# A change to a kernel

A Trainium2 kernel in raw Bass. Each change is traced through the code before it is run; then its result is given, and at the end why.

## The inputs

From the reference program:

~~~python
D_MODEL = 1024
BATCH = 1
SEQ = 1024
DEPTH = 2
N_MIXERS = 2
EXPAND = 2
D_INNER = EXPAND * D_MODEL
POOL_WINDOWS = (2, 4, 8, 16)
N_POOL_GROUPS = len(POOL_WINDOWS)
POOL_GROUP_DIM = D_INNER // N_POOL_GROUPS
SB_HEADS = 16
SB_QK_DIM = 64
SB_V_DIM = D_INNER // SB_HEADS
SB_QK_WIDTH = SB_HEADS * SB_QK_DIM
Q_BLOCK = 128
RMS_EPS = 1e-6
N_POOL_LAYERS = (DEPTH + 1) // 2
N_SB_LAYERS = DEPTH // 2
DEPTH_2 = 1
CHUNK = 64
N_MIXERS_2 = 3
N_LAYERS_A = len(range(0, DEPTH_2, N_MIXERS_2))
N_LAYERS_B = len(range(1, DEPTH_2, N_MIXERS_2))
N_LAYERS_C = len(range(2, DEPTH_2, N_MIXERS_2))
D_FF = 4 * D_MODEL
CONV_W = 4
GDN_DK = 128
GDN_DV = 128
GDN_HEADS = D_MODEL // GDN_DK
GDN_QK = GDN_HEADS * GDN_DK
GDN_V = GDN_HEADS * GDN_DV
GDN_CONV_CH = 2 * GDN_QK + GDN_V
GDN_IN = GDN_CONV_CH + GDN_V + 2 * GDN_HEADS
S5_GROUP = 16
S5_GROUPS = D_MODEL // S5_GROUP
S5_STATE = 64
M2_INNER = 2 * D_MODEL
M2_HEAD_DIM = 64
M2_HEADS = M2_INNER // M2_HEAD_DIM
M2_GROUPS = 8
def setup_inputs(seed=0):
    out = dict(first_inputs(seed))
    for name, value in second_inputs(seed + 1).items():
        if name != "x":
            out[name + "_2"] = value
    return out
def setup_inputs(seed=0):
    import zlib
    import numpy as np
    out = dict(_drawn_inputs(seed))
    spreads = {}
    factors = {'pool_scale': 4.441,
     'norm_mix_g_2': 3.075,
     'norm_mlp_g_2': 11.326,
     'gdn_o_norm_g_2': 17.82,
     'final_norm_g_2': 7.672}
    for name, (base, spread) in spreads.items():
        noise = np.random.default_rng([zlib.crc32(name.encode()), seed]).standard_normal(out[name].shape)
        drawn = base * np.exp(spread * noise) if base else spread * noise
        out[name] = __import__('jax').numpy.asarray(drawn.astype(out[name].dtype))
    for name, factor in factors.items():
        out[name] = (out[name] * factor).astype(out[name].dtype)
    return out
~~~

## The kernel

This version passes the check below. Parts that the changes do not touch are left out, as marked.

~~~python
import concourse.bass as bass
from concourse import mybir
from concourse.alu_op_type import AluOpType as ALU
from contextlib import ExitStack, contextmanager
import numpy as np
F32, F32R = mybir.dt.float32, mybir.dt.float32r
ACT = mybir.ActivationFunctionType
P = 128
S, D, DI = 1024, 1024, 2048
HALF = 512
KC, TT = D // P, S // P
GROUPS, WINDOWS = 4, (2, 4, 8, 16)
PAD = max(WINDOWS)
EPS = 1e-6
class Tally:
    def __init__(self, start=0):
        self.base, self.n, self.turn, self.per = start, 0, None, 0
    def add(self, k=1):
        self.n += k
        return self.value()
    def value(self, ahead=0):
        v = self.base + self.n + ahead
        assert v > 0 or self.turn is None
        return v if self.turn is None else self.turn * self.per + v
# ... lines 25 to 28 left out
def turns(engine, count, per_turn):
    with engine.Fori(0, count) as i:
        for tally, per in per_turn:
            assert tally.turn is None and tally.n == 0 or tally.turn is None
            tally.base, tally.n, tally.turn, tally.per = tally.base + tally.n, 0, i, per
        yield i
        for tally, per in per_turn:
            assert tally.n == per, (tally.n, per)
    for tally, per in per_turn:
        tally.base, tally.n, tally.turn, tally.per = tally.base + per * count, 0, None, 0
SB_HEADS, SB_QK = 16, 64
HEADS, TAPS, LEVELS = 8, 4, 7
LEVEL0, BLK = 4, 16
LN_EXP = 'natural_log_exp_and_others'
def build(nc, t, out):
    ctx = ExitStack()
    with ctx:
        at = [16640]
        def place(name, shape, dt=F32, offset=None):
            size = int(np.prod(shape[1:])) * 4
            if offset is None:
                offset = at[0]
                at[0] += (size + 31) // 32 * 32
            assert offset + size <= 229344, (name, offset + size)
            return nc.alloc_sbuf_tensor_at(name, shape, dt, offset=offset)
        def sem(name):
            return ctx.enter_context(nc.semaphore(name))
# ... lines 56 to 58 left out
        inv = place("inv_rms", [P, S])
        gains = place("norm_gains", [P, 6, KC])
        ident = place("identity", [P, P])
        mean_of = place("mean_matrix", [P, P])
        eps_col = place("eps_column", [P, 3])
        A_hi = place("state_a_hi", [P, KC, S], F32R)
        A_lo = place("state_a_lo", [P, KC, S], F32R)
        free0 = at[0]
# ... lines 67 to 79 left out
        squares = [nc.alloc_sbuf_tensor_at(f"squares_{s}", [P, S], F32, offset=free0 + KC * S * 4 + s * S * 4) for s in range(2)]
        at[0] = free0
# ... lines 82 to 92 left out
        beta = [place(f"beta_{c}", [P, HALF]) for c in range(4)]
# ... lines 94 to 97 left out
        at[0] = free0
        hacc_o = place("stream_again", [P, KC, S])
        B_hi, B_lo = place("state_b_hi", [P, KC, S], F32R), place("state_b_lo", [P, KC, S], F32R)
        y_stage = [place(f"mixed_staged_{s}", [P, S]) for s in range(2)]
        squares_o = [place(f"squares_o_{s}", [P, S]) for s in range(2)]
# ... lines 103 to 110 left out
        at[0] = free0
        y_g = place("delta_mixed", [P, HEADS, S])
        kT, qT, qn, k_next = (place(n, [P, S]) for n in ("k_conv", "q_or_v_conv", "q_normed", "k_normed_next"))
        qn, k_next = (x[:, :].rearrange("p (c n) -> p c n", n=P) for x in (qn, k_next))
        vT = qT
        xc = place("conv_in", [P, TAPS - 1 + S])
        gT = place("delta_gate", [P, S])
        kn, qd, Gb = (place(n, [P, TT, P]) for n in ("k_normed", "q_decayed", "log_decay_row"))
        vn, kd, Dm, QD, NT, X, XT, oT = (place(n, [P, TT, P]) for n in
            ("v_by_token", "k_to_chunk_end", "decay_matrix", "qk_decayed", "system_T", "inverse", "inverse_T", "o_T"))
# ... lines 121 to 127 stand in the diff
        outer = place("inverse_blocks_outer", [TT * P // BLK, BLK * BLK // 4])
        neg_low = place("minus_strict_lower", [TT * P // BLK, BLK, BLK])
        abT = nc.alloc_sbuf_tensor_at("ab_T", [64, S], F32, offset=X.manual_sbuf_range[0])
        gT8 = nc.alloc_sbuf_tensor_at("g_T", [8, S], F32, offset=XT.manual_sbuf_range[0])
# ... lines 132 to 137 stand in the diff
        last_row = place("last_row_ones", [P, P])
        g_dram = nc.dram_tensor("log_decay_dram", (HEADS, S), F32).ap()
        nb_dram = nc.dram_tensor("system_blocks_dram", (P // BLK, TT, BLK, BLK), F32).ap()
        xb_dram = nc.dram_tensor("inverse_blocks_dram", (P // BLK, TT, BLK, BLK), F32).ap()
        stream_dram = nc.dram_tensor("stream_dram", (P, KC, S), F32).ap()
        y_dram = nc.dram_tensor("mixed_dram", (P, 2 * KC, S), F32).ap()
        psum = ctx.enter_context(nc.psum_tensor("banks", [P, 8, HALF], F32))
        weights_landed = [sem(f"weights_landed_{s}") for s in range(2)]
        weights_hi, weights_lo = sem("weights_hi_done"), sem("weights_lo_done")
        bank_full, bank_free = sem("bank_full"), sem("bank_free")
        consts_landed, consts_made, dve_step = sem("consts_landed"), sem("consts_made"), sem("dve_step")
        x_landed = [sem(f"x_landed_{j}") for j in range(4)]
        stream_done, state_hi, state_lo, square_done = sem("stream_done"), sem("state_hi"), sem("state_lo"), sem("square_done")
        norm_pe, norm_dve, norm_act = sem("norm_pe"), sem("norm_dve"), sem("norm_act")
        gate_in, gate_silu = sem("gate_in"), sem("gate_silu")
        pooled_in, pooled_hi_done, pooled_lo_done = sem("pooled_in"), sem("pooled_hi_done"), sem("pooled_lo_done")
        y_in, y_hi_done, y_lo_done = sem("y_in"), sem("y_hi_done"), sem("y_lo_done")
        out_stored, stream_saved = sem("out_stored"), sem("stream_saved")
        stream_back = [sem(f"stream_back_{s}") for s in range(2)]
        y_early_back = sem("y_early_back")
        logits_made, logits_taken, stick_masked, stick_scanned = sem("logits_made"), sem("logits_taken"), sem("stick_masked"), sem("stick_scanned")
        a_made, a_turned, a_hi_done, a_lo_done = sem("a_made"), sem("a_turned"), sem("a_hi_done"), sem("a_lo_done")
        values_done, o_taken, ones_set, pool_step, qk_first = sem("values_done"), sem("o_taken"), sem("ones_set"), sem("pool_step"), sem("qk_first")
        staged_in, qk_hi_done, qk_lo_done, v_hi_done, v_lo_done = sem("staged_in"), sem("qk_hi_done"), sem("qk_lo_done"), sem("v_hi_done"), sem("v_lo_done")
# ... lines 162 to 169 stand in the diff
        d_pe, d_dve, d_act = sem("delta_products"), sem("delta_vector"), sem("delta_scalar")
# ... lines 171 to 177 stand in the diff
        blocks_saved, blocks_back, inverse_saved, x_blocks = sem("blocks_saved"), sem("blocks_back"), sem("inverse_saved"), sem("x_blocks")
        block_step, row_asked = sem("block_step"), sem("row_asked")
        p_pe, p_dve, p_act, p_pool = sem("prep_products"), sem("prep_vector"), sem("prep_scalar"), sem("prep_masked")
        row_landed, silu_in, silu_done, conv_step = sem("row_landed"), sem("silu_in"), sem("silu_done"), sem("conv_step")
        pre_pe, pre_dve, pre_act, pre_pool, g_saved = sem("pre_products"), sem("pre_vector"), sem("pre_scalar"), sem("pre_pool"), sem("g_saved")
        c_consts, rescaled, relu_in, relu_hi, relu_lo = sem("delta_consts_landed"), sem("rescaled"), sem("relu_in"), sem("relu_hi"), sem("relu_lo")
        yg_hi, yg_lo = sem("delta_y_hi"), sem("delta_y_lo")
# ... lines 185 to 195 left out
        class Events:
# ... lines 197 to 208 left out
            def did(self, name, ins):
                kind = 0 if (self.mine, 0) in EVENTS and name in EVENTS[self.mine, 0][1] else 1
                s, names = EVENTS[self.mine, kind]
                assert names[self.next[kind] % len(names)] == name, (name, names[self.next[kind] % len(names)])
                self.next[kind] += 1
# ... lines 214 to 220 stand in the diff
        def out_triples(hop):
            return [(x // OUT_K, x % OUT_K) for x in range(8 * OUT_K) if OUT_AT + x * OUT_HOPS // (8 * OUT_K) == hop]
# ... lines 223 to 243 left out
        def _(sp):
# ... lines 245 to 256 left out
            def load(src, k, asked=None):
                slot = tile.fixed % 2
                sp.wait_ge(weights_lo, tile.value(1))
                if asked:
# ... lines 261 to 274 stand in the diff
                sp.wait_ge(weights_lo, tile.value(1))
                both = raw[slot][:, :].rearrange("p (k n) -> p k n", k=KC)
                sp.dma_start(both[:, :, 0:SB_QK], w_in1[:, :, bass.ds(h * SB_QK, SB_QK)]).then_inc(weights_landed[slot], 16)
                sp.dma_start(both[:, :, SB_QK:P], w_in1[:, :, bass.ds(h * SB_QK + QK, SB_QK)]).then_inc(weights_landed[slot], 16)
# ... lines 279 to 355 left out
            sp.wait_ge(ab_landed, 48)
# ... lines 357 to 372 stand in the diff
            sp.dma_start(g_dram, GT8[:, :, :].rearrange("h c n -> h (c n)")).then_inc(g_saved, 16)
            sp.wait_ge(g_saved, 16)
            ev = Events(sp, "sp")
            def load_row(e):
                sp.dma_start(Gb[:, :, :].rearrange("p c n -> p (c n)"), g_dram[bass.ds(e, 1), :].rearrange("a n -> (a n)").partition_broadcast(P)).then_inc(row_landed, 16)
# ... lines 378 to 387 left out
            def place_blocks():
# ... lines 389 to 391 left out
                for b in range(NB):
                    r = slice(b * BLK, b * BLK + BLK)
                    sp.dma_start(X[r, :, r], xb_dram[b].rearrange("c r n -> r c n"), allow_slow_non_contiguous=True).then_inc(x_blocks, 16)
            load(w_in2[:, :, D + P:D + 2 * P], KC)
            load(w_in2[:, :, P:2 * P], KC)
# ... lines 397 to 402 stand in the diff
                sp.sem_inc(row_asked, 1)
                load_row(e + 1)
            with turns(sp, HEADS - 2, [(tile, 4), (nbs, 16 * NB), (xbs, 16)]) as e:
# ... lines 406 to 450 left out
        def _(pool):
# ... lines 452 to 457 left out
            pool.affine_select(out=ident[:, :], in_=ident[:, :], compare_op=ALU.not_equal, fill=1.0, base=0,
                               pattern=[[-1, P]], channel_multiplier=1).then_inc(consts_made, 1)
# ... lines 460 to 464 left out
            pool.affine_select(out=steps_on[:, :, :], in_=steps_on[:, :, :], compare_op=ALU.is_ge, fill=0.0, base=0,
                               pattern=[[1, GROUPS], [-1, 4]], channel_multiplier=0).then_inc(consts_made, 1)
            for g, w in enumerate(WINDOWS):
# ... lines 468 to 473 stand in the diff
                for c in range(KC - 1):
# ... lines 475 to 527 left out
            with turns(pool, H2, [(z_r, 2 * NS), (sc_r, 2 * NS), (gt_r, 2), (pst, 16)]):
                for b in range(2):
                    slots(b, 2, NS)
# ... lines 531 to 554 stand in the diff
            def decay_matrix(f):
                pool.wait_ge(row_landed, rw.add(16))
                pool.sem_inc(mask_begun, 1)
                ev.did("dsub", pool.tensor_tensor(Dm[:, :, :], Gb[:, :, :], per_chunk(Gn, f), ALU.subtract))
                ev.wait("pool", "dsub")
                pool.sem_inc(mask_begun, 1)
                ev.did("maskD", pool.affine_select(out=Dm[:, :, :], in_=Dm[:, :, :], compare_op=ALU.is_ge, fill=-1e5, base=0,
                                                   pattern=[[0, TT], [1, P]], channel_multiplier=-1))
# ... lines 563 to 612 left out
        def _(pe):
# ... lines 614 to 616 left out
            def gemm(kc, cols, rhs, ready=None):
# ... lines 618 to 620 left out
                for m in range(cols):
                    for h in range(2):
# ... lines 623 to 625 left out
                        for k in range(kc):
                            if ready and m == h == 0:
                                ready()
                            at = (k * cols + m) * P
# ... lines 630 to 635 left out
            def norm(squares=squares):
                for k in range(KC):
                    pe.wait_ge(square_done, sq.add())
# ... lines 639 to 653 stand in the diff
                    pe.wait_ge(x_landed[c // 2], 16)
                for kh in range(2):
                    bank = half.fixed % 4
                    pe.wait_ge(bank_free, half.value(1))
# ... lines 658 to 699 left out
            def gemm_part(part_tile, h, k0, k1, rhs, end=KC):
                slot, bank = part_tile % 2, half.fixed % 2
                if k0 == 0:
                    if h == 0:
                        pe.wait_ge(weights_lo, tile.value(3))
                        tile.add()
                    pe.wait_ge(bank_free, half.value(3))
                for k in range(k0, k1):
                    hi, lo = rhs(k, slice(h * HALF, h * HALF + HALF))
                    whi, wlo = w_hi[slot][:, k * P:k * P + P], w_lo[slot][:, k * P:k * P + P]
                    pe.matmul(psum[:, bank, :], whi, hi, start=(k == 0), stop=False)
                    pe.matmul(psum[:, bank, :], whi, lo, start=False, stop=False)
                    last = pe.matmul(psum[:, bank, :], wlo, hi, start=False, stop=(k == end - 1))
                if k1 == end:
                    half.add()
                    last.then_inc(bank_full, 1)
# ... lines 716 to 806 left out
            Bs = lambda k, c: (B_hi[:, k, c], B_lo[:, k, c])
            for grp in range(2):
                pe.wait_ge(y_split_lo, ysp.add(8))
# ... lines 810 to 833 stand in the diff
                if kind == "last":
# ... lines 835 to 854 left out
            def scores_k(h):
                ev.wait("dve", "NT0" if h else "kn")
                for c in range(4 * h, 4 * h + 4):
                    last = pe.matmul(psum[:, 7, (c % 4) * P:(c % 4) * P + P], k_next[:, c, :], k_next[:, c, :], start=True, stop=True)
                ev.did(f"scores_k{h}", last)
# ... lines 860 to 889 left out
            def head(kind):
# ... lines 891 to 958 left out
                else:
# ... lines 960 to 966 left out
                    fill()
                    ev.wait("act", "oln")
                    assert at_hop[0] == HOPS
# ... lines 970 to 983 stand in the diff
                head("full")
            ev.head = HEADS - 1
            v_silu[0] = 4 * HEADS - 1
# ... lines 987 to 1031 left out
        def _(act):
# ... lines 1033 to 1035 left out
            def split_weights(done):
                slot = tile.fixed % 2
                tile.add()
                act.wait_ge(weights_landed[slot], landed[slot].add(16))
                if done is not None:
                    act.wait_ge(bank_full, done)
                act.activation(w_hi[slot][:, :], raw[slot][:, :], ACT.Copy).then_inc(weights_hi, 1)
            def root(dst, mean, which):
                act.activation(dst, mean, ACT.Ln, bias=eps_col[:, which:which + 1]).then_inc(norm_act, 1)
                act.wait_ge(norm_act, nd.add())
                act.activation(dst, dst, ACT.Exp, scale=-0.5).then_inc(norm_act, 1)
                nd.add()
            two_banks = lambda b: psum[:, b:b + 2, :].rearrange("p b n -> p (b n)")
            def finish(g, hacc=hacc, squares=squares):
                act.wait_ge(stream_done, sdone.add())
                act.preload_act_table_set(LN_EXP)
                for k in range(KC):
                    if g is not None:
                        act.activation(A_hi[:, k, :], hacc[:, k, :], ACT.Copy, scale=gains[:, g, k:k + 1]).then_inc(state_hi, 1)
                    if k >= 2:
                        act.wait_ge(norm_pe, npe.value(k - 1))
# ... lines 1057 to 1078 stand in the diff
            finish(0)
            halves.add(16)
# ... lines 1081 to 1180 left out
            act.wait_ge(bank_full, halves.value())
            slots(1, 0, NS, project=False, last=True)
            yb = [Tally(), Tally()]
            with turns(act, 4, [(tile, 2), (landed[0], 16), (landed[1], 16), (halves, 4), (yb[0], 16), (yb[1], 16)]) as i:
                for m in range(2):
                    split_weights(halves.value())
# ... lines 1187 to 1206 stand in the diff
                sdn.add()
                if convolved:
                    act.wait_ge(conv_done, cd_in.add())
# ... lines 1210 to 1225 stand in the diff
                return act.activation(dst, src, ACT.Copy)
            flat = lambda x: x[:, :, :].rearrange("p c n -> p (c n)")
# ... lines 1228 to 1248 left out
            def head(kind):
# ... lines 1250 to 1304 left out
                ev.did("oln", act.activation(flat(vn), bl(6), ACT.Ln, bias=eps_col[:, 0:1], scale=float(D // P)))
                ev.wait("act", "oln")
                ev.did("ors", act.activation(flat(vn), flat(vn), ACT.Exp, scale=-0.5))
# ... lines 1308 to 1317 stand in the diff
            silu(vT, True)
            act.preload_act_table_set(LN_EXP)
            with turns(act, HEADS - 1, [(tile, 4), (landed[0], 32), (landed[1], 32), (halves, 8), (sl_in, 1), (cd_in, 3), (sdn, 4)]) as e:
# ... lines 1321 to 1374 left out
        def _(dve):
# ... lines 1376 to 1379 left out
            def chain(ins):
                ins.then_inc(dve_step, 1)
                dve.wait_ge(dve_step, step.add())
            def split_weights():
                slot = tile.fixed % 2
                dve.wait_ge(weights_hi, tile.add())
                dve.tensor_tensor(w_lo[slot][:, :], raw[slot][:, :], w_hi[slot][:, :].bitcast(F32), ALU.subtract).then_inc(weights_lo, 1)
            def take():
                bank = half.fixed % 4
                dve.wait_ge(bank_full, half.add())
                return psum[:, bank, :]
# ... lines 1391 to 1598 left out
            slots(0, 2, NS)
# ... lines 1600 to 1634 stand in the diff
                assert PRE[name] == pre[0], name
                ins.then_inc(pre_dve, 1)
            def after(name):
                dve.wait_ge(pre_dve, PRE[name])
# ... lines 1639 to 1650 stand in the diff
            dve.wait_ge(c_consts, 16 * 7)
# ... lines 1652 to 1660 stand in the diff
            after("g")
            did("G", dve.tensor_tensor_scan(GT8[:, :, :].rearrange("h c n -> h (c n)"), reset[:, :, :].rearrange("h c n -> h (c n)"), gT8[:, :], 0.0, ALU.mult, ALU.add))
            cst = Tally()
            def evac(h):
                src = take2()
                dve.tensor_tensor(xc[:, TAPS - 1 + h * HALF:TAPS - 1 + (h + 1) * HALF], src, inv[:, h * HALF:(h + 1) * HALF], ALU.mult).then_inc(bank_free, 1)
            def tap(dst, i, which, done=conv_done):
                w = conv_w[:, i, which]
                if i == 0:
                    dve.wait_ge(bank_free, half.value(4))
                    dve.tensor_scalar(dst[:, :], xc[:, 0:S], w, None, ALU.mult).then_inc(conv_step, 1)
                else:
                    dve.wait_ge(conv_step, cst.value())
                    ins = dve.scalar_tensor_tensor(out=dst[:, :], in0=xc[:, i:i + S], scalar=w, in1=dst[:, :], op0=ALU.mult, op1=ALU.add)
# ... lines 1675 to 1693 stand in the diff
            did("dl", dve.tensor_tensor(kdec_s[:, :, :], glast[:, :, :], Gn[:, :, :], ALU.subtract))
# ... lines 1695 to 1700 stand in the diff
            bl = lambda b: psum[:, b:b + 2, :].rearrange("p b n -> p (b n)")
            b3 = lambda b: psum[:, b:b + 2, :].rearrange("p b (c n) -> p (b c) n", n=P)
            one = lambda i: slice(i, i + 1) if isinstance(i, int) else bass.ds(i, 1)
# ... lines 1704 to 1718 left out
                ev.did("kdec", dve.tensor_tensor(kd[:, :, :], b3(2), per_chunk(kdec_s, f), ALU.mult))
# ... lines 1720 to 1741 left out
            def head(kind, e):
# ... lines 1743 to 1822 left out
                ev.did("y1", dve.tensor_tensor(flat(oT), flat(oT), flat(vn), ALU.mult))
# ... lines 1824 to 1838 stand in the diff
                tap(vT, i, slice(2 * HEADS, 2 * HEADS + 1))
            dve.wait_ge(conv_done, 3)
            split_weights()
            k_to_end(0)
# ... lines 1843 to 1849 stand in the diff
            for e, kind in ((HEADS - 2, "last_gate"), (HEADS - 1, "last")):
# ... lines 1851 to 1942 left out
~~~

## The check

Each version is built for the chip and then run in the instruction-level simulator with its race detector on. The run must end, and the outputs must be finite and agree with the reference within bounds. A version can fail by a data race, a semaphore race, a deadlock, NaN or inf, wrong values, a read of memory that it has not written, or a refusal by the build. The simulator fills memory that was never written with NaN and refuses most reads of bytes that still belong to an earlier tile.

## Change 1, to the kernel above

~~~diff
--- before.py
+++ after.py
@@ -121,7 +121,6 @@
         Db = place("decay_times_beta", [P, TT, P])
         P1 = place("inverse_step", [P, TT, P // 2])
         St, R, vw = (place(n, [P, P]) for n in ("delta_state", "delta_residual", "delta_v_new"))
-        lmask = place("level_masks", [P, LEVELS - LEVEL0, P // 2])
         Gn, bn, glast, kdec_s, cd_s, eg_s = (place(n, [P, HEADS, TT]) for n in
             ("log_decay_by_token", "beta_by_token", "log_decay_chunk_end", "decay_to_end", "chunk_decay", "minus_decay_by_token"))
         Nb, Xb = (place(n, [TT * P // BLK, BLK, BLK]) for n in ("system_blocks_T", "inverse_blocks"))
@@ -132,6 +131,8 @@
         GT8 = nc.alloc_sbuf_tensor_at("log_decay_T", [8, TT, P], F32, offset=oT.manual_sbuf_range[0])
         reset = nc.alloc_sbuf_tensor_at("chunk_reset", [8, TT, P], F32, offset=NT.manual_sbuf_range[0])
         sp8 = nc.alloc_sbuf_tensor_at("softplus_T", [8, S], F32, offset=QD.manual_sbuf_range[0])
+        at[0] = max(at[0], free0 + 28 * S * 4)
+        lmask = place("level_masks", [P, LEVELS - LEVEL0, P // 2])
         conv_w = place("conv_taps", [P, TAPS, 3 * HEADS])
         o_gain = place("o_norm_gain", [P, 1])
         head_par = place("head_parameters", [8, 4])
@@ -162,8 +163,8 @@
         v_staged_in, v_turned = sem("v_staged_in"), sem("v_turned")
         sb_gate_in, gate_sig_done, sb_gate_silu, y_saved = sem("sb_gate_in"), sem("gate_sig_done"), sem("sb_gate_silu"), sem("y_saved")
         ab_landed = sem("ab_landed")
-        PRE = {n: i + 1 for i, n in enumerate(["ones", "zeros", "ab0", "ab1", "ax", "cl", "sp", "decay", "g", "G", "Gn", "bn", "gl", "dl", "neg"])}
-        PRA = {n: i + 1 for i, n in enumerate(["exp", "ln", "alog", "beta", "kdec", "cd", "eg"])}
+        PRE = {n: i + 1 for i, n in enumerate(["ones", "zeros", "eps", "ab0", "ab1", "ax", "cl", "sp", "decay", "g", "G", "Gn", "bn", "gl", "dl", "neg"])}
+        PRA = {n: i + 1 for i, n in enumerate(["alog", "exp", "ln", "beta", "kdec", "cd", "eg"])}
         mask_begun, delta_room = sem("mask_begun"), sem("delta_room")
         y_back = [sem(f"y_back_{s}") for s in range(2)]
         y_split_hi, y_split_lo = sem("y_split_hi"), sem("y_split_lo")
@@ -171,7 +172,9 @@
         conv_done = sem("conv_done")
         pool_chunk, pool_squared, pool_summed, pool_mean = sem("pool_chunk_final"), sem("pool_squared"), sem("pool_summed"), sem("pool_mean")
         mix_chunk, mix_squared, mix_summed, mix_mean = sem("mix_chunk_final"), sem("mix_squared"), sem("mix_summed"), sem("mix_mean")
-        mix_begun = sem("mix_begun")
+        mid_chunk, mid_squared, mid_summed, mid_mean, mid_means_joined = (sem(n) for n in
+            ("mid_chunk_final", "mid_squared", "mid_summed", "mid_mean", "mid_means_joined"))
+        conv_in_zeroed = sem("conv_in_zeroed")
         last_chunk, last_squared, last_summed, last_mean = sem("last_chunk_final"), sem("last_squared"), sem("last_summed"), sem("last_mean")
         last_scaled, last_turned, last_copied, last_root = sem("last_gained"), sem("last_turned"), sem("last_copied"), sem("last_root")
         out_by_dve, out_by_act = sem("out_scaled_by_vector"), sem("out_scaled_by_scalar")
@@ -214,7 +217,7 @@
                 ins.then_inc(s, 1)
         HOPS = 34
         MEAN_BANK = 2
-        PRE_POOL = 6 + 2 * (LEVELS - LEVEL0)
+        PRE_POOL = 3 + 2 * (LEVELS - LEVEL0)
         def triples(hop):
             return [(x // KC, x % KC) for x in range(64) if x * HOPS // 64 == hop]
         OUT_K, OUT_AT, OUT_HOPS = KC - 1, 6, 25
@@ -261,14 +264,32 @@
                     sp.sem_inc(asked, 1)
                 sp.dma_start(raw[slot][:, :].rearrange("p (k n) -> p k n", k=k), src).then_inc(weights_landed[slot], 16)
                 tile.add()
-            with turns(sp, GROUPS, [(tile, 14)]) as g:
+            def vec2(dst, src):
+                sp.dma_start(dst, src, allow_slow_non_contiguous=True).then_inc(c_consts, 16)
+            def delta_const(i):
+                if i < TAPS:
+                    vec2(conv_w[:, i, :], t["gdn_conv_w_2"][0, i].rearrange("(k p) -> p k", p=P))
+                elif i == TAPS:
+                    vec2(o_gain[:, :], t["gdn_o_norm_g_2"].rearrange("a p -> p a"))
+                elif i == TAPS + 1:
+                    vec2(head_par[:, 0:1], t["gdn_a_log_2"].rearrange("a p -> p a"))
+                elif i == TAPS + 2:
+                    vec2(head_par[:, 1:2], t["gdn_dt_bias_2"].rearrange("a p -> p a"))
+            def load_group(g, last=False):
                 for c in range(4):
                     load(w_in0[:, :, bass.ds(g * 512 + c * P, P)], KC)
                     load(w_in0[:, :, bass.ds(g * 512 + DI + c * P, P)], KC)
+                    if last and c:
+                        delta_const(c - 1)
                 for m in range(2):
                     load(w_grp[:, bass.ds(g * 4, 4), m * 256:m * 256 + 256], 4)
                 for m in range(4):
                     load(w_out0[:, bass.ds(g * 4, 4), m * 256:m * 256 + 256], 4)
+                    if last:
+                        delta_const(3 + m)
+            with turns(sp, GROUPS - 1, [(tile, 14)]) as g:
+                load_group(g)
+            load_group(GROUPS - 1, True)
             QK, V0 = SB_HEADS * SB_QK, 2 * SB_HEADS * SB_QK
             def load_qk(h):
                 slot = tile.fixed % 2
@@ -357,16 +378,6 @@
             sp.sem_inc(weights_landed[slot], 16)
             tile.add()
             load(w_in2[:, :, D:D + P], KC)
-            sp.wait_ge(stream_done, 4)
-            sp.dma_start(stream_dram, hacc_o[:, :, :]).then_inc(stream_saved, 16)
-            sp.wait_ge(delta_room, 1)
-            def vec2(dst, src):
-                sp.dma_start(dst, src, allow_slow_non_contiguous=True).then_inc(c_consts, 16)
-            for tap in range(TAPS):
-                vec2(conv_w[:, tap, :], t["gdn_conv_w_2"][0, tap].rearrange("(k p) -> p k", p=P))
-            vec2(o_gain[:, :], t["gdn_o_norm_g_2"].rearrange("a p -> p a"))
-            vec2(head_par[:, 0:1], t["gdn_a_log_2"].rearrange("a p -> p a"))
-            vec2(head_par[:, 1:2], t["gdn_dt_bias_2"].rearrange("a p -> p a"))
             load(w_in2[:, :, 0:P], KC)
             load(w_in2[:, :, 2 * D:2 * D + P], KC)
             sp.wait_ge(pre_dve, PRE["G"])
@@ -397,6 +408,8 @@
             fetch_blocks()
             load(w_in2[:, :, 3 * D:3 * D + P], KC)
             place_blocks()
+            sp.wait_ge(rescaled, KC)
+            sp.dma_start(stream_dram, hacc_o[:, :, :]).then_inc(stream_saved, 16)
             ev.prep = 1
             def next_row(e):
                 ev.now("dve", "qd")
@@ -468,6 +481,19 @@
                 pool.memset(win_inv[:, g:g + 1], 1.0 / w).then_inc(consts_made, 1)
                 for s in range(PAD):
                     pool.memset(win_fix[:, g, s:s + 1], w / min(s + 1, w)).then_inc(consts_made, 1)
+            pool.memset(last_row[:, :], 1.0).then_inc(pre_pool, 1)
+            pool.memset(lmask[:, :, :], 1.0).then_inc(pre_pool, 1)
+            pool.wait_ge(pre_pool, 2)
+            pool.affine_select(out=last_row[:, :], in_=last_row[:, :], compare_op=ALU.is_ge, fill=0.0, base=-(P - 1),
+                               pattern=[[0, P]], channel_multiplier=1).then_inc(pre_pool, 1)
+            for l in range(LEVEL0, LEVELS):
+                w = 1 << l
+                v = lmask[:, l - LEVEL0, :].rearrange("p (b w) -> p b w", w=w)
+                pool.affine_select(out=v, in_=v, compare_op=ALU.is_ge, fill=0.0, base=-w, pattern=[[-2 * w, P // (2 * w)], [0, w]],
+                                   channel_multiplier=1).then_inc(pre_pool, 1)
+                pool.wait_ge(pre_pool, 4 + 2 * (l - LEVEL0))
+                pool.affine_select(out=v, in_=v, compare_op=ALU.is_ge, fill=0.0, base=2 * w - 1, pattern=[[2 * w, P // (2 * w)], [0, w]],
+                                   channel_multiplier=-1).then_inc(pre_pool, 1)
             def sum_squares(chunk, squared, summed, total, square):
                 pool.wait_ge(chunk, 1)
                 pool.memset(total[:, :], 0.0).then_inc(summed, 1)
@@ -531,24 +557,18 @@
                     slots(1 - b, 0, 2)
             slots(0, 2, NS)
             slots(1, 0, NS, last=True)
+            for c in range(1, KC - 1):
+                for w in range(2):
+                    pool.wait_ge(mid_squared, 2 * c + w + 1)
+                    if c > 1:
+                        pool.wait_ge(mid_summed, 2 * c + w - 3)
+                    pool.tensor_tensor(y_stage[w][:, :], y_stage[w][:, :], squares_o[w][:, :], ALU.add).then_inc(mid_summed, 1)
             pool.wait_ge(delta_room, 1)
-            pool.memset(last_row[:, :], 1.0).then_inc(pre_pool, 1)
-            pool.memset(xc[:, 0:TAPS - 1], 0.0).then_inc(pre_pool, 1)
-            pool.memset(lmask[:, :, :], 1.0).then_inc(pre_pool, 1)
-            pool.memset(neg_low[:, :, :], -1.0).then_inc(pre_pool, 1)
-            pool.wait_ge(pre_pool, 4)
-            pool.affine_select(out=last_row[:, :], in_=last_row[:, :], compare_op=ALU.is_ge, fill=0.0, base=-(P - 1),
-                               pattern=[[0, P]], channel_multiplier=1).then_inc(pre_pool, 1)
+            pool.memset(xc[:, 0:TAPS - 1], 0.0).then_inc(conv_in_zeroed, 1)
+            pool.memset(neg_low[:, :, :], -1.0).then_inc(conv_in_zeroed, 1)
+            pool.wait_ge(conv_in_zeroed, 2)
             pool.affine_select(out=neg_low[:, :, :], in_=neg_low[:, :, :], compare_op=ALU.is_gt, fill=0.0, base=0,
-                               pattern=[[1, BLK], [-1, BLK]], channel_multiplier=0).then_inc(pre_pool, 1)
-            for l in range(LEVEL0, LEVELS):
-                w = 1 << l
-                v = lmask[:, l - LEVEL0, :].rearrange("p (b w) -> p b w", w=w)
-                pool.affine_select(out=v, in_=v, compare_op=ALU.is_ge, fill=0.0, base=-w, pattern=[[-2 * w, P // (2 * w)], [0, w]],
-                                   channel_multiplier=1).then_inc(pre_pool, 1)
-                pool.wait_ge(pre_pool, 7 + 2 * (l - LEVEL0))
-                pool.affine_select(out=v, in_=v, compare_op=ALU.is_ge, fill=0.0, base=2 * w - 1, pattern=[[2 * w, P // (2 * w)], [0, w]],
-                                   channel_multiplier=-1).then_inc(pre_pool, 1)
+                               pattern=[[1, BLK], [-1, BLK]], channel_multiplier=0).then_inc(conv_in_zeroed, 1)
             ev = Events(pool, "pool")
             rw, nbb, bst = Tally(), Tally(), Tally()
             per_chunk = lambda x, f: x[:, slice(f, f + 1) if isinstance(f, int) else bass.ds(f, 1), :].rearrange("p a c -> p c a").to_broadcast([P, TT, P])
@@ -639,15 +659,6 @@
                     for h in range(2):
                         last = pe.matmul(psum[:, 5 + h, :], mean_of[:, :], squares[k % 2][:, h * HALF:(h + 1) * HALF], start=(k == 0), stop=(k == KC - 1))
                     last.then_inc(norm_pe, 1)
-            def norm_both(squares):
-                for k in range(KC):
-                    for w, bank in enumerate((5, 3)):
-                        pe.wait_ge(square_done, sq.add())
-                        if w == k == 0:
-                            pe.wait_ge(bank_free, half.value(4))
-                        for h in range(2):
-                            last = pe.matmul(psum[:, bank + h, :], mean_of[:, :], squares[w][:, h * HALF:(h + 1) * HALF], start=(k == 0), stop=(k == KC - 1))
-                        last.then_inc(norm_pe, 1)
             pe.wait_ge(consts_made, N_CONSTS)
             for c in range(TT):
                 if c % 2 == 0:
@@ -810,24 +821,34 @@
                 with turns(pe, 4, [(tile, 2), (half, 4)]):
                     for m in range(2):
                         gemm(KC, 1, (A, Bs)[grp])
-            norm_both(squares_o)
-            pe.wait_ge(state_lo, st_lo.add(KC))
             def ring_tile():
                 base = tile.fixed
                 for h in range(2):
                     gemm_part(base, h, 0, KC, A)
+            base = [tile.fixed]
+            for k in range(KC):
+                pe.wait_ge(state_lo, st_lo.add())
+                gemm_part(base[0], 0, k, k + 1, A)
+            for w in range(2):
+                for part, x in enumerate((y_stage, squares_o)):
+                    pe.wait_ge(*((mid_squared, 2 * KC - 1 + w) if part else (mid_summed, 2 * (KC - 2) - 1 + w)))
+                    for h in range(2):
+                        last = pe.matmul(psum[:, 4 + 2 * w + h, :], mean_of[:, :], x[w][:, h * HALF:(h + 1) * HALF], start=(part == 0), stop=(part == 1))
+                last.then_inc(mid_mean, 1)
+            gemm_part(base[0], 1, 0, KC, A)
             ring_tile()
-            pe.wait_ge(pre_pool, PRE_POOL)
-            for part in range(2):
-                ring_tile()
             pe.wait_ge(pre_dve, PRE["G"])
             pe.wait_ge(pre_act, PRA["beta"])
             for c in range(TT):
                 pe.transpose(psum[:, 4, c * 8:c * 8 + 8], GT8[:, c, :], ident[0:8, 0:8])
                 last = pe.transpose(psum[:, 6, c * 8:c * 8 + 8], abT[32:40, c * P:c * P + P], ident[32:40, 32:40])
             last.then_inc(pre_pe, 1)
+            base[0] = tile.fixed
+            gemm_part(base[0], 0, 0, KC, A)
+            pe.wait_ge(pre_pool, PRE_POOL)
             pe.wait_ge(pre_dve, PRE["Gn"])
             pe.matmul(psum[:, 5, 0:64], last_row[:, :], Gn[:, :, :].rearrange("p h c -> p (h c)"), start=True, stop=True).then_inc(pre_pe, 1)
+            gemm_part(base[0], 1, 0, KC, A)
             ev = Events(pe, "pe")
             def hop(n, kind):
                 base = tile_at[0]
@@ -970,14 +991,20 @@
             v_silu = [0]
             for h in range(2):
                 norm_sum("k", h)
-            for h in range(2):
-                scores_k(h)
-            ring_tile()
+            base[0] = tile.fixed
+            gemm_part(base[0], 0, 0, 4, A)
+            scores_k(0)
+            gemm_part(base[0], 0, 4, 6, A)
+            scores_k(1)
+            gemm_part(base[0], 0, 6, KC, A)
+            gemm_part(base[0], 1, 0, KC, A)
             for h in range(2):
                 norm_sum("q", h)
+            base[0] = tile.fixed
+            gemm_part(base[0], 0, 0, KC, A)
             turn_k()
             scores()
-            ring_tile()
+            gemm_part(base[0], 1, 0, KC, A)
             with turns(pe, HEADS - 1, [(tile, 4), (half, 8), (blk, 16 * P // BLK)]) as e:
                 ev.head = e
                 v_silu[0] = 4 * e + 3
@@ -1057,22 +1084,6 @@
                     act.activation(squares[k % 2][:, :], hacc[:, k, :], ACT.Square).then_inc(square_done, 1)
                 act.wait_ge(norm_pe, npe.add(KC))
                 root(inv[:, :], two_banks(5), 0)
-            def finish_both():
-                act.wait_ge(stream_done, sdone.add())
-                act.preload_act_table_set(LN_EXP)
-                for k in range(KC):
-                    if k:
-                        act.wait_ge(norm_pe, npe.value(2 * k - 1))
-                    act.activation(squares_o[0][:, :], hacc_o[:, k, :], ACT.Square).then_inc(square_done, 1)
-                    act.activation(A_hi[:, k, :], hacc_o[:, k, :], ACT.Copy, scale=gains[:, 3, k:k + 1]).then_inc(state_hi, 1)
-                    if k:
-                        act.wait_ge(norm_pe, npe.value(2 * k))
-                    act.activation(squares_o[1][:, :], hacc_o[:, k, :], ACT.Square, scale=gains[:, 2, k:k + 1]).then_inc(square_done, 1)
-                act.wait_ge(norm_pe, npe.add(2 * KC))
-                root(y_stage[0][:, :], two_banks(5), 0)
-                act.wait_ge(norm_dve, 1)
-                root(inv[:, :], y_stage[1][:, :], 1)
-                sdone.add()
             act.wait_ge(consts_landed, 16 * N_CONST_DMA)
             act.wait_ge(consts_made, N_CONSTS)
             split_weights(None)
@@ -1187,20 +1198,31 @@
                     halves.add(2)
                     act.wait_ge(y_back[m], yb[m].add(16))
                     act.activation(B_hi[:, bass.ds(2 * i + m, 1), :].rearrange("p a n -> p (a n)"), y_stage[m][:, :], ACT.Copy).then_inc(y_split_hi, 1)
-            with turns(act, 4, [(tile, 2), (landed[0], 16), (landed[1], 16), (halves, 4)]):
-                for m in range(2):
-                    split_weights(halves.value())
-                    halves.add(2)
-            finish_both()
+            for c in range(KC):
+                split_weights(halves.value())
+                halves.add(2)
+                act.wait_ge(mid_chunk, c + 1)
+                act.activation(A_hi[:, c, :], hacc_o[:, c, :], ACT.Copy, scale=gains[:, 3, c:c + 1]).then_inc(state_hi, 1)
+                for w in range(2):
+                    if c >= 2:
+                        act.wait_ge(mid_summed, 2 * c - 3 + w)
+                    act.activation((squares_o if c else y_stage)[w][:, :], hacc_o[:, c, :], ACT.Square,
+                                   scale=gains[:, 2, c:c + 1] if w else 1.0).then_inc(mid_squared, 1)
             act.preload_act_table_set(LN_EXP)
+            split_weights(halves.value())
+            halves.add(2)
+            act.wait_ge(c_consts, 16 * 7)
+            act.activation(head_par[:, 2:3], head_par[:, 0:1], ACT.Exp).then_inc(pre_act, 1)
+            act.wait_ge(mid_means_joined, 1)
+            root(inv[:, :], inv[:, :], 1)
+            root(vn[:, :, :].rearrange("p c n -> p (c n)"), two_banks(4), 0)
+            sdone.add(2)
             split_weights(halves.value())
             halves.add(2)
             act.wait_ge(pre_dve, PRE["cl"])
             act.activation(sp8[:, :], sp8[:, :], ACT.Exp).then_inc(pre_act, 1)
             act.wait_ge(pre_act, PRA["exp"])
             act.activation(sp8[:, :], sp8[:, :], ACT.Ln, bias=1.0).then_inc(pre_act, 1)
-            act.wait_ge(c_consts, 16 * 7)
-            act.activation(head_par[:, 2:3], head_par[:, 0:1], ACT.Exp).then_inc(pre_act, 1)
             act.activation(abT[32:40, :], abT[32:40, :], ACT.Sigmoid).then_inc(pre_act, 1)
             sl_in, cd_in, sdn = Tally(), Tally(), Tally()
             def silu(buf, convolved=False):
@@ -1210,16 +1232,6 @@
                 else:
                     act.wait_ge(silu_in, sl_in.add())
                 act.activation(buf[:, :], buf[:, :], ACT.Silu).then_inc(silu_done, 1)
-            for part in range(3):
-                split_weights(halves.value())
-                halves.add(2)
-                if part < 2:
-                    silu((kT, qT)[part], True)
-            act.preload_act_table_set(LN_EXP)
-            act.wait_ge(pre_dve, PRE["dl"])
-            act.activation(kdec_s[:, :, :], kdec_s[:, :, :], ACT.Exp).then_inc(pre_act, 1)
-            act.activation(cd_s[:, :, :], glast[:, :, :], ACT.Exp).then_inc(pre_act, 1)
-            act.activation(eg_s[:, :, :], Gn[:, :, :], ACT.Exp).then_inc(pre_act, 1)
             ev = Events(act, "act")
             rl = Tally()
             def copy3(dst, src):
@@ -1308,10 +1320,22 @@
                 if kind == "last":
                     split_weights(halves.value())
                     halves.add(2)
+            split_weights(halves.value())
+            halves.add(2)
+            silu(kT, True)
             squares_k(1)
+            act.preload_act_table_set(LN_EXP)
+            act.wait_ge(pre_dve, PRE["dl"])
+            act.activation(kdec_s[:, :, :], kdec_s[:, :, :], ACT.Exp).then_inc(pre_act, 1)
+            act.activation(cd_s[:, :, :], glast[:, :, :], ACT.Exp).then_inc(pre_act, 1)
+            act.activation(eg_s[:, :, :], Gn[:, :, :], ACT.Exp).then_inc(pre_act, 1)
             decays()
             norm_roots("k")
+            split_weights(halves.value())
+            halves.add(2)
+            silu(qT, True)
             squares_q()
+            act.preload_act_table_set(LN_EXP)
             norm_roots("q")
             split_weights(halves.value())
             halves.add(2)
@@ -1600,35 +1624,31 @@
             slots(1, 0, NS, project=False, last=True)
             take_o(1, 1)
             ysh, back = Tally(KC), [Tally(), Tally()]
-            for grp in range(2):
-                with turns(dve, 4, [(tile, 2), (half, 4)] + [(ysh, 2), (back[0], 16), (back[1], 16)] * (grp == 0)) as i:
-                    for m in range(2):
-                        split_weights()
-                        if grp == 0:
-                            dve.wait_ge(y_split_hi, ysh.add())
-                            one = lambda x: x[:, bass.ds(2 * i + m, 1), :].rearrange("p a n -> p (a n)")
-                            dve.tensor_tensor(one(B_lo), y_stage[m][:, :], one(B_hi).bitcast(F32), ALU.subtract).then_inc(y_split_lo, 1)
-                            dve.wait_ge(stream_back[m], back[m].add(16))
-                        for h in range(2):
-                            src = take()
-                            dst = hacc_o[:, bass.ds(2 * i + m, 1), h * HALF:h * HALF + HALF].rearrange("p a n -> p (a n)")
-                            dve.tensor_tensor(dst, dst, src, ALU.add).then_inc(bank_free, 1)
-            dve.wait_ge(bank_free, half.value(4))
-            dve.sem_inc(stream_done, 1)
-            for k in range(KC):
+            with turns(dve, 4, [(tile, 2), (half, 4), (ysh, 2), (back[0], 16), (back[1], 16)]) as i:
+                for m in range(2):
+                    split_weights()
+                    dve.wait_ge(y_split_hi, ysh.add())
+                    one = lambda x: x[:, bass.ds(2 * i + m, 1), :].rearrange("p a n -> p (a n)")
+                    dve.tensor_tensor(one(B_lo), y_stage[m][:, :], one(B_hi).bitcast(F32), ALU.subtract).then_inc(y_split_lo, 1)
+                    dve.wait_ge(stream_back[m], back[m].add(16))
+                    for h in range(2):
+                        src = take()
+                        dst = hacc_o[:, bass.ds(2 * i + m, 1), h * HALF:h * HALF + HALF].rearrange("p a n -> p (a n)")
+                        dve.tensor_tensor(dst, dst, src, ALU.add).then_inc(bank_free, 1)
+            for c in range(KC):
+                split_weights()
+                for h in range(2):
+                    src = take()
+                    dst = hacc_o[:, c, h * HALF:h * HALF + HALF]
+                    dve.tensor_tensor(dst, dst, src, ALU.add).then_inc(bank_free, 1)
+                dve.wait_ge(bank_free, half.value(4))
+                dve.sem_inc(mid_chunk, 1)
                 dve.wait_ge(state_hi, sth.add())
-                dve.scalar_tensor_tensor(out=A_lo[:, k, :], in0=hacc_o[:, k, :], scalar=gains[:, 3, k:k + 1],
-                                         in1=A_hi[:, k, :].bitcast(F32), op0=ALU.mult, op1=ALU.subtract).then_inc(state_lo, 1)
-            dve.wait_ge(norm_act, nact.add(2))
-            chain(dve.tensor_scalar(y_stage[1][:, :], psum[:, 5:7, :].rearrange("p b n -> p (b n)"), EPS, None, ALU.mult))
-            dve.tensor_tensor(y_stage[1][:, :], y_stage[1][:, :], psum[:, 3:5, :].rearrange("p b n -> p (b n)"), ALU.add).then_inc(norm_dve, 1)
-            for k in range(KC):
-                dve.scalar_tensor_tensor(out=hacc_o[:, k, :], in0=hacc_o[:, k, :], scalar=gains[:, 2, k:k + 1], in1=y_stage[0][:, :],
-                                         op0=ALU.mult, op1=ALU.mult).then_inc(rescaled, 1)
-            dve.wait_ge(rescaled, KC)
-            dve.sem_inc(stream_done, 1)
-            dve.wait_ge(norm_act, nact.add(2))
+                dve.scalar_tensor_tensor(out=A_lo[:, c, :], in0=hacc_o[:, c, :], scalar=gains[:, 3, c:c + 1],
+                                         in1=A_hi[:, c, :].bitcast(F32), op0=ALU.mult, op1=ALU.subtract).then_inc(state_lo, 1)
+            dve.sem_inc(stream_done, 2)
             dve.sem_inc(delta_room, 1)
+            split_weights()
             pre = [0]
             def did(name, ins):
                 pre[0] += 1
@@ -1639,12 +1659,16 @@
             did("ones", dve.memset(reset[:, :, :], 1.0))
             after("ones")
             did("zeros", dve.memset(reset[:, :, 0:1], 0.0))
-            split_weights()
+            dve.wait_ge(mid_mean, 1)
+            did("eps", dve.tensor_scalar(inv[:, :], psum[:, 4:6, :].rearrange("p b n -> p (b n)"), EPS, None, ALU.mult))
+            after("eps")
+            dve.wait_ge(mid_mean, 2)
+            dve.tensor_tensor(inv[:, :], inv[:, :], psum[:, 6:8, :].rearrange("p b n -> p (b n)"), ALU.add).then_inc(mid_means_joined, 1)
+            dve.wait_ge(norm_act, nact.add(2))
             for h in range(2):
                 src = take2()
                 hs = slice(h * HALF, h * HALF + HALF)
-                ins = dve.tensor_tensor(abT[:, hs], src[0:64, :], inv[0:64, hs], ALU.mult)
-                ins.then_inc(bank_free, 1)
+                dve.tensor_tensor(abT[:, hs], src[0:64, :], inv[0:64, hs], ALU.mult).then_inc(bank_free, 1)
             dve.wait_ge(bank_free, half.value(4))
             dve.sem_inc(pre_dve, 2)
             pre[0] += 2
@@ -1652,9 +1676,14 @@
             did("ax", dve.tensor_scalar(gT8[:, :], abT[0:8, :], head_par[:, 1:2], None, ALU.add))
             after("ax")
             did("cl", dve.tensor_scalar(sp8[:, :], gT8[:, :], 40.0, None, ALU.min))
+            dve.wait_ge(norm_act, nact.add(2))
+            def rescale(first, end):
+                for k in range(first, end):
+                    dve.scalar_tensor_tensor(out=hacc_o[:, k, :], in0=hacc_o[:, k, :], scalar=gains[:, 2, k:k + 1], in1=vn[:, :, :].rearrange("p c n -> p (c n)"),
+                                             op0=ALU.mult, op1=ALU.mult).then_inc(rescaled, 1)
+            rescale(0, 2)
             dve.wait_ge(pre_act, PRA["ln"])
             did("sp", dve.tensor_tensor(sp8[:, :], sp8[:, :], gT8[:, :], ALU.max))
-            dve.wait_ge(pre_act, PRA["alog"])
             did("decay", dve.tensor_scalar(head_par[:, 3:4], head_par[:, 2:3], -1.0, None, ALU.mult))
             after("decay")
             did("g", dve.tensor_scalar(gT8[:, :], sp8[:, :], head_par[:, 3:4], None, ALU.mult))
@@ -1675,19 +1704,19 @@
                     ins.then_inc(conv_step if i < TAPS - 1 else done, 1)
                 if i < TAPS - 1:
                     cst.add()
-            dve.wait_ge(pre_pool, PRE_POOL)
-            for part in range(2):
-                split_weights()
-                for h in range(2):
-                    evac(h)
-                for i in range(TAPS):
-                    tap((kT, qT)[part], i, slice((1 - part) * HEADS, (1 - part) * HEADS + 1))
-                dve.wait_ge(conv_done, part + 1)
             split_weights()
+            dve.wait_ge(conv_in_zeroed, 1)
+            for h in range(2):
+                evac(h)
             dve.wait_ge(pre_pe, 1)
             pg = lambda b: psum[:, b, 0:64].rearrange("p (c h) -> p h c", h=8)
             did("Gn", dve.tensor_copy(Gn[:, :, :], pg(4)))
             did("bn", dve.tensor_copy(bn[:, :, :], pg(6)))
+            for i in range(TAPS):
+                tap(kT, i, slice(HEADS, HEADS + 1))
+            split_weights()
+            dve.wait_ge(conv_done, 1)
+            evac(0)
             dve.wait_ge(pre_pe, 2)
             did("gl", dve.tensor_copy(glast[:, :, :].rearrange("p h c -> p (h c)"), psum[:, 5, 0:64]))
             after("gl")
@@ -1695,6 +1724,9 @@
             dve.wait_ge(pre_act, PRA["eg"])
             did("neg", dve.tensor_scalar(eg_s[:, :, :], eg_s[:, :, :], -1.0, None, ALU.mult))
             after("neg")
+            evac(1)
+            for i in range(2):
+                tap(qT, i, slice(0, 1))
             ev = Events(dve, "dve")
             sdn, cdn = Tally(3), Tally(3)
             flat = lambda x: x[:, :, :].rearrange("p c n -> p (c n)")
@@ -1824,15 +1856,21 @@
                 dve.wait_ge(silu_done, sdn.value(1 if kind == "last" else 3))
                 sdn.add(4)
                 ev.wait("dve", "y1")
+                dve.wait_ge(stream_saved, 32)
                 yb = y_g[:, one(e), :].rearrange("p a n -> p (a n)")
                 ev.did("y2", dve.scalar_tensor_tensor(out=yb, in0=flat(oT), scalar=o_gain[:, :], in1=(kT if kind == "last" else gT)[:, :], op0=ALU.mult, op1=ALU.mult))
                 if kind == "last":
                     ev.wait("dve", "y2")
             normed_k()
+            tap(qT, 2, slice(0, 1))
             system(0)
             system(1)
+            tap(qT, 3, slice(0, 1))
+            split_weights()
+            dve.wait_ge(conv_done, 2)
             for h in range(2):
                 evac(h)
+            rescale(2, KC)
             normed_q()
             ev.wait("dve", "qn")
             for i in range(TAPS):
@@ -1843,7 +1881,6 @@
             scores_decayed()
             q_decayed()
             evac(0)
-            dve.wait_ge(stream_saved, 32)
             with turns(dve, HEADS - 2, [(tile, 4), (half, 8), (cst, 9), (sdn, 4), (cdn, 3)]) as e:
                 ev.head = e
                 head("full", e)
~~~

### Trace

1. Hunks in order.
- `lmask` moves behind `at[0] = max(at[0], free0 + 28 * S * 4)`; everything placed between its old and its new place slides.
- `PRE` gains "eps"; `PRA` starts with "alog".
- New semaphores `mid_*` and `conv_in_zeroed`; `mix_begun` goes. `PRE_POOL` becomes 3+6=9.
- SP: delta constants load in the peeled last pool group; the stream save moves behind `rescaled`.
- Pool: `last_row` and `lmask` are made at the start; partial square sums in `y_stage`; `xc` and `neg_low` after `delta_room`.
- PE: `norm_both` goes; means go to banks 4-7; projections are split by `gemm_part`.
- ACT: `finish_both` goes; squares are taken per chunk; roots go into `inv` and `vn`.
- DVE: per-chunk state split, `eps`, `rescale`, reordered taps, `stream_saved` wait inside `head`.

2. Constant counts. `delta_const(c - 1)` for c=1..3 gives 0,1,2; `delta_const(3 + m)` gives 3..6. Seven DMAs give 112, matching `wait_ge(c_consts, 16 * 7)`. Tile loads remain 3*14+14=56.

3. Pre counts. `ones` 1, `zeros` 2, `eps` 3, `sem_inc(pre_dve, 2)` 5, `ax` 6: these agree with `PRE`. ACT issues alog, exp, ln, sigmoid: 1..4, so `wait_ge(pre_act, PRA["ln"])`=3 also covers alog. Pool: memsets 1 and 2, `last_row` 3, then for l=4 the first select is 4 and the wait is 4; l=5 waits 6, l=6 waits 8, end 9.

4. Partial sums. ACT c=0 writes `y_stage`, c>=1 writes `squares_o`. Pool c=1, w=0 waits `mid_squared` 3, the third square. ACT c=2, w=0 waits `mid_summed` 2*2-3=1, which is Pool's c=1, w=0. For c=7 it waits 11+w, and Pool's c=6 gives 11+w. PE waits 11+w for `y_stage[w]` and 15+w for `squares_o[w]`. Chunks 0..6 plus 7 are all counted.

5. Does ACT overwrite A too early? The second group multiplies `Bs`; A was read in group 0. `mid_chunk` c+1 follows a group-1 `bank_full`, and PE matmuls complete in program order, so A is free. `y_stage` at c=0 is behind the last B split through the same chain.

6. Mean banks. DVE reads 4:6 after `mid_mean` 1 while PE may write 6 and 7: separate banks. It reads 6:8 after `mid_mean` 2. ACT reads 4:6 after `mid_means_joined`. PE's transposes into 4 and 6 wait `PRA["beta"]`, issued after that root. The arithmetic matches the old one: EPS times the plain mean plus the scaled mean. `norm_act` rises by 2 for `inv`, then 2 for `vn`, matching DVE's two waits.

7. Byte layout from `free0`, unit 4096. Old stream layout: `hacc_o` 0-8, `B_hi` 8-16, `B_lo` 16-24, `y_stage` 24-26, `squares_o` 26-28. So `squares_o[1]` is bytes 110592..114688.
Delta layout: `y_g` 8 units; four conv/norm buffers to 12; `xc` is 1027*4=4108, padded 4128, so 13 units+32; `gT` 14+32; three to 17+32; eight to 25+32; `Db` to 26+32=106528; `P1` 2048 to 108576; `St`,`R`,`vw` 1536 to 110112; six 256-byte tables to 111648; `Nb`,`Xb` 2048 to 113696; `outer` 256 to 113952; `neg_low` 1024 to 114976.
The `max` does not bind (114976 > 114688), so the final total is the same sum as before, and no space refusal follows. With the 768-byte `lmask` in its old place, `neg_low` began at 114720, past 114688. It now begins at 113952 and shares 113952..114688 with `squares_o[1]`, columns 840..1023, on partitions 0..63.

8. Is the first write to `neg_low` ordered after the last use of `squares_o[1]`? Pool: `pool.wait_ge(delta_room, 1)`, memset `xc`, then `pool.memset(neg_low[:, :, :], -1.0)`. Pool's own last wait on squares is c=6, w=1: `mid_squared` 14. The square of c=7, w=1 is number 16.
DVE gives `delta_room`: at c=7 it does `sem_inc(mid_chunk, 1)`, waits `state_hi` (ACT's `A_hi` copy), issues `A_lo`, then `sem_inc(stream_done, 2)` and `sem_inc(delta_room, 1)`. No wait on `mid_squared` or `mid_mean` stands there.
ACT issues the two c=7 squares after that `A_hi` copy, so DVE's wait does not cover them. Nothing holds the memset behind ACT's write of `squares_o[1]`, nor behind PE's later read, which waits `mid_squared` 16 and then feeds banks 6 and 7.

9. Could another edge close it? The old code gave `delta_room` after DVE's two `norm_act` waits, hence after all squares and sums. Those waits left with the removed block. The new `dve.wait_ge(mid_mean, ...)` lines stand after the `delta_room` increment. `conv_in_zeroed` is given by Pool and protects only later readers. The pair Pool write against ACT write and PE read stays unordered.

10. Other early delta writes. `xc` head lies at unit 12, in `B_hi`; PE's last read precedes DVE's last take. `reset` in `NT`, units 21+32 B to 22+32 B, is in `B_lo`, equally free. `gT8` reaches 32 bytes into `y_stage[0]` but comes after `mid_mean` 2. `vn` lies in `B_lo` and is written after the means. Whether left-out code uses `vn` as scratch before `rescale(2, KC)` is not shown.

11. Stream save. `rescale(0,2)` and `rescale(2,KC)` give 8; SP waits 8 after `place_blocks`, and `y_g`, at the bytes of `hacc_o`, is written behind `stream_saved` 32. Third-tile weights are loaded before that SP wait, so no cycle appears in the printed lines.
Taps: q's `evac(0)` follows `conv_done` 1, and tap 0 follows both halves.

12. Ranking. The counts close. The open fault is the slid `neg_low` memset over the tail of `squares_o[1]` after a `delta_room` that now comes too early. The accesses have no ordering on any schedule, so the race detector is expected to report it before any value comparison. The forecast is a data race.

Verdict before the run: it fails with a data race (chance of passing: 7 in 100).

### Result

The version failed with a data race.

~~~text
RaceCondition: Single-core race (core 0)
WRITE(minus_strict_lower_158) without proper synchronization with prior op WRITE(squares_o_1_116) which is Activation instruction #917, but this WRITE is only synchronized with Activation instructions through #915.
Prior Instruction I-10467 : ACT Activation wait:S[mid_summed]>=12 out=[dt.float32@squares_o_1_116_set:[[1024, 128], [1, 1024]]] in=[dt.float32@stream_again_110_set+7168:[[8192, 128], [1, 1024]], 0, dt.float32@norm_gains_56_set+23:[[48, 128], [1, 1]], 0] func=ActivationFunctionType.Square  update:S[mid_squared]++1
Current Instruction I-1598 :  PL Memset out=[dt.float32@minus_strict_lower_158_set:[[256, 64], [1, 256]]] mode=Const constant=3212836864  update:S[conv_in_zeroed]++1
Prior Instruction Traceback:
  File 
~~~

## Trying a fix

Step 8 found this: `minus_strict_lower` is `neg_low`, and Activation #917 is the c=7, w=1 Square into `squares_o[1]`, waiting `mid_summed` 12. Synchronization reaches only #915. Pool needs PE's last read finished, not just ACT's write: `mid_mean` 2 supplies both.

~~~diff
--- before.py
+++ after.py
@@ -565,4 +565,5 @@
                     pool.tensor_tensor(y_stage[w][:, :], y_stage[w][:, :], squares_o[w][:, :], ALU.add).then_inc(mid_summed, 1)
             pool.wait_ge(delta_room, 1)
+            pool.wait_ge(mid_mean, 2)
             pool.memset(xc[:, 0:TAPS - 1], 0.0).then_inc(conv_in_zeroed, 1)
             pool.memset(neg_low[:, :, :], -1.0).then_inc(conv_in_zeroed, 1)
~~~

PE waits `mid_squared` 16 before the matmuls that raise `mid_mean` to 2, so the memset follows ACT's write and PE's read. Pool's partial sums precede the new wait, and DVE needs `conv_in_zeroed` only after its own `mid_mean` 2 wait, so no cycle arises. No count or space total changes. The main risk is a fault hidden until now, such as left-out code using `vn` before `rescale(2, KC)`. Chance of passing: 77 in 100.

The patched version passed the check.

The run confirms that the wait ends the reported race and that no deadlock or later fault follows in the check, so the possible `vn` fault raised in the forecast did not show; the patched version was not run on a chip. The patch cures the fault. Its place also holds the `xc` memset, which needs no such wait, so that memset gives up its overlap with the last squares and mean matmuls.

## Why change 1 failed

A write that reuses bytes must be ordered behind their last use, by `delta_room` or by a further wait of the writer, as in the patched version, where `delta_room` still comes early; the rule comes from the code. In the passing kernel two `norm_act` waits stood before it, and `neg_low` began at `free0`+114720, past the squares.

A chip is exposed too: by the Trainium skill's architecture page, unsynchronised access to one memory is a real hazard. The memset could spoil the mean, or the square `neg_low`. Not run on a chip.

The trace in hindsight. The forecast was right. Steps 7 and 8 decided it and hold, and step 9 tied the fault to the removed `norm_act` waits. Step 10 left open whether omitted code uses `vn` as scratch before `rescale(2, KC)`, and step 11 judged cycles from printed lines only; the run of the patched version found no fault there. The PE read of `squares_o[1]`, also named in step 8, is not in the message, and the repair covers it as well.

To carry over. When a change moves a "room is free" increment earlier or slides overlaid buffers, add up the byte ranges again and check that each new writer is ordered, by that increment or by a wait of its own, behind the last write and read of every old buffer whose bytes it shares.
